# A change to a kernel

A Trainium2 kernel in raw Bass. Each change is traced through the code before it is run; then its result is given, and at the end why.

## The inputs

From the reference program:

~~~python
D_MODEL = 1024
BATCH = 1
SEQ = 256
DEPTH = 2
N_A_LAYERS = DEPTH // 2
N_B_LAYERS = DEPTH - N_A_LAYERS
D_FF = 2816
CHUNK = 128
GMLP_HALF = 2 * D_MODEL
GMLP_GROUPS = 16
GMLP_GROUP_DIM = GMLP_HALF // GMLP_GROUPS
N_HEADS = 8
QK_NOPE = 128
QK_ROPE = 64
V_DIM = 128
KV_RANK = 256
Q_RANK = 512
Q_BLOCK = 128
ROPE_THETA = 10000.0
RMS_EPS = 1e-6
LN_EPS = 1e-5
NEG_INF = -1e30
DEPTH_2 = 1
RET_HEADS = 4
RET_DK = 64
RET_DV = 128
RET_QK = RET_HEADS * RET_DK
RET_V = RET_HEADS * RET_DV
FOX_HEADS = 8
FOX_DH = 64
FOX_W = FOX_HEADS * FOX_DH
D_FF_2 = -(-8 * D_MODEL // (3 * 256)) * 256
ROPE_BASE = 10000.0
EPS = 1e-6
IN_SIZES = (RET_QK, RET_QK, RET_V, RET_V, FOX_W, FOX_W, FOX_W, FOX_HEADS, D_MODEL, D_MODEL)
IN_COLS = sum(IN_SIZES)
_drawn_inputs = setup_inputs
def setup_inputs(seed=0):
    out = dict(first_inputs(seed))
    for name, value in second_inputs(seed + 1).items():
        if name != "x":
            out[name + "_2"] = value
    return out
def setup_inputs(seed=0):
    import zlib
    import numpy as np
    out = dict(_drawn_inputs(seed))
    spreads = {}
    factors = {'ffn_post_g': 3.545,
     'mix_pre_g': 2.775,
     'gmlp_ln_g': 6.568,
     'gmlp_ln_b': 6.641,
     'gmlp_b_s': 4.179,
     'kv_norm_g': 4.416,
     'kv_a_norm_g': 4.601,
     'mla_q_norm_g': 8.0,
     'g_mix_2': 6.411,
     'g_ret_norm_2': 8.0,
     'g_fox_q_2': 8.0,
     'g_fox_k_2': 8.0,
     'g_ffn_2': 7.154}
    for name, (base, spread) in spreads.items():
        noise = np.random.default_rng([zlib.crc32(name.encode()), seed]).standard_normal(out[name].shape)
        drawn = base * np.exp(spread * noise) if base else spread * noise
        out[name] = __import__('jax').numpy.asarray(drawn.astype(out[name].dtype))
    for name, factor in factors.items():
        out[name] = (out[name] * factor).astype(out[name].dtype)
    return out
~~~

## The kernel

This version passes the check below. Parts that the changes do not touch are left out, as marked.

~~~python
from contextlib import ExitStack
import math
import numpy as np
import concourse.bass as bass
from concourse import mybir
ALU = mybir.AluOpType
ACT = mybir.ActivationFunctionType
AX_X = mybir.AxisListType.X
F32 = mybir.dt.float32
F32R = mybir.dt.float32r
I32 = mybir.dt.int32
P = 128
# ... lines 13 to 46 left out
def build(nc, a, out):
    S, D = a["x"].shape[1:]
# ... lines 49 to 51 left out
    FT = 256
    NF = F // FT
# ... lines 54 to 66 left out
    assert TT == 2 and KC == 8 and F % FT == 0 and GD == P and ROPE == 64 and a["w_ukv"].shape[1] == H * KVW
# ... lines 68 to 72 left out
    with ctx:
# ... lines 74 to 76 left out
        def sem(name):
            if name not in sems:
                sems[name] = ctx.enter_context(nc.semaphore(name))
            return sems[name]
# ... lines 81 to 85 left out
        hthi = sb("hthi", [P, 2, S], F32R)
        htlo = sb("htlo", [P, 2, S], F32R)
# ... lines 88 to 90 left out
        hid = sb("hid", [P, TT, FT])
# ... lines 92 to 100 left out
        ps = ctx.enter_context(nc.psum_tensor("ps", [P, 8, BANK], F32))
# ... lines 102 to 138 left out
        decay = view(o + 3840, HR, 3 * P)
        assert o + 5952 <= 16384
        upto, ones = hid[:, 0, 0:P], hid[:, 0, P:2 * P]
        gret = gpost[:, 1, 0:512]
        gqk = sb("gqk", [P, 2])
        f_high_low = whi[:, 4, 0:16 * KC].rearrange("p (c n) -> p c n", n=16)
        cos2, sin2 = sb("cos2", [P, TT, RH]), sb("sin2", [P, TT, RH])
        bfor = sb("bfor", [P, 8])
        logf, cum4 = view(o + 5888, 3, TT * 8), view(o + 5632, TT, P)
        cumt = cum4.rearrange("p t n -> p (t n)")
        f_t = cumt[0:16, :]
# ... lines 150 to 155 stand in the diff
        gain_rows = []
        row = 0
        for names, ap in (
            (("ffn00", "ffn01", "ffn10", "ffn11"), a["ffn_pre_g"].rearrange("l f (c p) -> (l f c) p", p=P)),
            (("mix0", "mix1"), a["mix_pre_g"].rearrange("l (c p) -> (l c) p", p=P)),
            (("kv",), a["kv_norm_g"].rearrange("(c p) -> c p", p=P)),
            (("mix2",), a["g_mix_2"][0].rearrange("(c p) -> c p", p=P)),
            (("ffn2",), a["g_ffn_2"][0].rearrange("(c p) -> c p", p=P)),
            (("kva",), a["kv_a_norm_g"].rearrange("(c p) -> c p", p=P)),
            (("q",), a["mla_q_norm_g"][0].rearrange("(c p) -> c p", p=P)),
            (("bs",), a["gmlp_b_s"][0]),
# ... lines 167 to 194 left out
        def after_ffn(k, following):
            post(k, 0, 0.5); post(k, 1, 0.5); pre(following, 0); pre(following, 1)
        def after_rows(k, following):
            post(k, 0, 1.0); post(k, 1, 1.0); pre(following, 0); pre(following, 1)
        pre("ffn00", 0); pre("ffn00", 1)
        after_ffn("ffn00", "mix0")
        root("ln", 1.0, LN_EPS, n=TT)
        after_rows("mix0", "ffn01")
        after_ffn("ffn01", "kv")
        root("kva", 1.0 / R_KV, RMS_EPS, n=TT)
        after_ffn("ffn10", "mix1")
        root("q0", 1.0 / R_Q, RMS_EPS); root("q1", 1.0 / R_Q, RMS_EPS)
        after_rows("mix1", "ffn11")
        after_ffn("ffn11", "mix2")
# ... lines 209 to 211 left out
        pre("ffn2", 0); pre("ffn2", 1)
# ... lines 213 to 245 left out
        def _(sp):
# ... lines 247 to 257 left out
            def gate_up(s, n, gate, up, col):
                load(s, n, (pair(s)[:, :, 0:FT], gate[:, 2 * s:2 * s + 2, bass.ds(col, FT)]),
                     (pair(s)[:, :, FT:2 * FT], up[:, 2 * s:2 * s + 2, bass.ds(col, FT)]))
# ... lines 261 to 270 left out
            def ffn_rest(w_gate, w_up, w_down, between=(), following=None, amid=None):
                gate, up, down = chunked(w_gate), chunked(w_up), chunked(w_down)
                if amid:
                    for s in range(4):
                        gate_up(s, take(s), gate, up, FT)
                    amid()
                for f in range(2):
                    rows(4 + f, take(4 + f), down, f)
                if not amid:
                    for s in range(4):
                        gate_up(s, take(s), gate, up, FT)
                ahead, behind = [n - 1 for n in use[:4]], [n - 1 for n in use[4:]]
                parts = len(between) + 1
                for part in range(parts):
                    with sp.Fori(1 + part * (NF - 2) // parts, 1 + (part + 1) * (NF - 2) // parts) as j:
                        for s in range(4):
                            gate_up(s, j + ahead[s], gate, up, j * FT + FT)
                        for f in range(2):
                            rows(4 + f, j + behind[f], down, j * 2 + f)
                    if part < len(between):
                        between[part]()
                for s in range(SLOTS):
                    use[s] += NF - 2
                xraw = extra(ffns[0])
                ffns[0] += 1
                for f in range(2):
                    for half in range(2):
                        cut = slice(half * BANK, (half + 1) * BANK)
                        sp.dma_start(xraw[:, f, cut], down[:, 2 * NF - 2 + f, cut]).then_inc(sem(f"end_in{f}"), 16)
                if following:
                    following()
            def ffn(w_gate, w_up, w_down, between=(), following=None):
                ffn_first(w_gate, w_up)
                ffn_rest(w_gate, w_up, w_down, between, following)
# ... lines 305 to 351 left out
            ffn_rest(a["ffn_w_gate"][0, 0], a["ffn_w_up"][0, 0], a["ffn_w_down"][0, 0],
# ... lines 353 to 379 left out
            ffn_rest(a["ffn_w_gate"][1, 0], a["ffn_w_up"][1, 0], a["ffn_w_down"][1, 0],
# ... lines 381 to 393 left out
            def mix2_tiles(first, last):
                for n in range(first, last):
# ... lines 396 to 463 left out
        def _(act):
            use = [0] * SLOTS
            seen = {}
            own = [0]
            def count(name, by=1):
                seen[name] = seen.get(name, 0) + by
                return seen[name]
            def high(s, n, gain=None, width=None, each=None):
# ... lines 472 to 480 left out
                else:
                    ins = nc.scalar.copy(whi[:, s, 0:width or UNIT], raw[:, s, 0:width or UNIT])
# ... lines 483 to 489 left out
            def following(gain=None, width=None):
                return lambda s: high(s, take(s), gain, width)
            def gated_tile(t, pre):
                nc.scalar.activation(hid[:, t, :], ps[:, 4 + t, 0:FT], ACT.Silu, scale=st(f"r_{pre}{t}")
                                     ).then_inc(sem("silu_done"), 1)
            def tile0():
                act.wait_ge(sem("tile0_done"), count("tile0_done"))
            def ffn_first(name, pre):
                more = following(name)
                act.wait_ge(*rooted(pre + "0"))
                tile0()
                gated_tile(0, pre)
                for s in range(3):
                    more(s)
                act.wait_ge(*rooted(pre + "1"))
                act.wait_ge(slot_used[3], use[3])
                gated_tile(1, pre)
# ... lines 507 to 513 stand in the diff
                    nc.scalar.copy(hthi[:].rearrange("p c n -> p (c n)"), ps[:, 6, :]).then_inc(sem("ht_high"), 1)
                def place_blocks(j):
                    act.wait_ge(sem("hid_blocks"), j + (turned + 1 - early))
                    for i in range(2):
                        for k in range(4):
                            out = hid_turned[32 * k:32 * k + 32, :].rearrange("p (ct i x) -> p i ct x", ct=4, i=4)[:, i]
                            ins = nc.scalar.copy(out, hid_blocks[32 * i:32 * i + 32, k * P:(k + 1) * P].rearrange(
                                "p (ct x) -> p ct x", ct=4))
                    ins.then_inc(sem("hid_turned"), 1)
                def turned_hidden(j):
                    act.wait_ge(sem("hid_direct"), j + (turned + 1 - early))
# ... lines 525 to 535 stand in the diff
                def tile(j, last=turned_hidden):
                    for s in range(3):
                        high(s, j + base[s], name)
                    act.wait_ge(slot_used[3], j + base[3])
                    for t in range(TT):
                        gated_tile(t, pre)
                    high(3, j + base[3], name)
                    if last is turned_hidden:
                        place_blocks(j)
                        act.wait_ge(slot_used[5], j + base[5])
                        turned_hidden(j)
                    for s in (4, 5):
# ... lines 548 to 556 stand in the diff
                for s in range(SLOTS):
                    use[s] += NF - 2
                n = count("ffns")
                xraw = extra(n - 1)
                for f in range(2):
                    act.wait_ge(sem(f"end_in{f}"), 32 * n)
                    nc.scalar.copy(xhi[:, f, :], xraw[:, f, :]).then_inc(sem("x_high"), 1)
                tile0()
                gated_tile(0, pre)
                turned_tile(0)
                last = slot_used[3], use[3]
                if then:
                    for s in range(2):
# ... lines 570 to 576 stand in the diff
                    return None
                then(2)
                return lambda: turned_tile(1), lambda: then(3)
            def latest(s):
                return slot_used[s], use[s]
            def squares(src, name, t, part):
                if sum_before[name]:
                    act.wait_ge(sem("sum_ready"), sum_before[name])
                nc.scalar.activation(sq_out[:, 0:src.shape[-1]] if part is None
                                     else sq_out[:, part * BANK:(part + 1) * BANK], src, ACT.Square,
                                     scale=square_scale.get(name, 1.0), accum_out=st("s_" + name)[:, part or 0:(part or 0) + 1]).then_inc(sem("sum_ready"), 1)
            def acc_squares(name, t, half):
# ... lines 589 to 591 left out
            def h_squares(name, t):
                count("h_new", 2)
                act.wait_ge(sem("h_new"), seen["h_new"])
                squares(h[:, t, :], f"{name}{t}", t, None)
            def flip_high(t, bank, at=0):
                act.wait_ge(sem("flip_full"), count("flip_full"))
                nc.scalar.copy(kthi[:, at:at + 4, t * P:(t + 1) * P], ps[:, bank, :].rearrange("p (c n) -> p c n", c=4)
# ... lines 599 to 639 left out
                def tile(i, par, more, first=False):
                    def evacuate(t):
                        return nc.scalar.activation(dst(t, i * 1024 + par * BANK), ps[:, 4 + 2 * par + t, :], func,
                                                    scale=st(f"r_{root}{t}"))
                    if first:
                        act.wait_ge(*rooted(root + "0"))
                        tile0()
                        evacuate(0)
                    for s in range(3):
                        more(s)
                    if first:
                        act.wait_ge(*rooted(root + "1"))
                    act.wait_ge(slot_used[3], i * 2 + (base[3] + par))
                    for t in range(1 if first else 0, TT):
                        ins = evacuate(t)
                    ins.then_inc(sem("wide_read"), 1)
                    more(3)
# ... lines 657 to 677 left out
            k = gain_col["ffn00"]
# ... lines 679 to 692 left out
            ffn_first("ffn00", "pre_ffn00")
# ... lines 694 to 699 left out
            rest = ffn_rest("ffn00", "pre_ffn00", following("mix0"), rotations)
            after_ffn("post_ffn00", "pre_mix0", rest)
            def spatial_weights():
                for r in range(GROUPS // 4):
                    act.wait_ge(sem("wst_full"), r + 1)
                    nc.scalar.copy(wst[:, 4 * r:4 * r + 4, :].rearrange("p g t -> p (g t)"), ps[:, r, :]
                                   ).then_inc(sem("wst_ready"), 1)
            wide(4, "mix0", "pre_mix0", ACT.Gelu_apprx_tanh, lambda t, c: vu[:, t, bass.ds(c, BANK)], following(), True,
                 spatial_weights)
            def place_mixed(n):
                act.wait_ge(sem("mix_blocks"), n)
                for i in range(2):
                    for k in range(4):
                        out = hid_turned[32 * k:32 * k + 32, :].rearrange("p (ct i x) -> p i ct x", ct=4, i=4)[:, i]
                        ins = nc.scalar.copy(out, hid_blocks[32 * i:32 * i + 32, k * P:(k + 1) * P].rearrange(
                            "p (ct x) -> p ct x", ct=4))
                ins.then_inc(sem("mix_placed"), 1)
            for r in range(GROUPS // 2):
                if r in MIX_BLOCKS:
# ... lines 719 to 721 left out
                    src = hid_turned
# ... lines 723 to 725 left out
                nc.scalar.copy(kthi[:, 2 * r:2 * r + 2, :].rearrange("p c n -> p (c n)"), src).then_inc(sem("flip_high"), 1)
# ... lines 727 to 733 left out
            after_rows("post_mix0", "pre_ffn01", done, following("ffn01"))
            ffn_first("ffn01", "pre_ffn01")
            highs([4, 5])
            rest = ffn_rest("ffn01", "pre_ffn01", following("kv", R_KV + ROPE))
            after_ffn("post_ffn01", "pre_kv", rest)
            more = following("ffn10")
# ... lines 740 to 757 left out
            nc.scalar.copy(kthi[:, 8:10, :].rearrange("p c n -> p (c n)"), ps[:, 6, :]).then_inc(sem("flip_high"), 1)
            act.wait_ge(sem("krt_full"), 1)
            for e in range(2):
                own = slice(64 * e, 64 * e + 64)
                nc.scalar.copy(krt2[own, e, :], ps[own, 7, 0:S]).then_inc(sem("krt_ready"), 1)
# ... lines 763 to 767 left out
            def keys_out(half):
                for b in range(2):
                    act.wait_ge(sem("knt_full"), 2 * half + b + 1)
                    nc.scalar.copy(knt[:, 4 * half + 2 * b:4 * half + 2 * b + 2, :].rearrange("p c n -> p (c n)"),
                                   ps[:, KEY_BANK[half] + b, :]).then_inc(sem("knt_ready"), 1)
# ... lines 773 to 779 left out
            rest = ffn_rest("ffn10", "pre_kv", following("mix1"))
# ... lines 781 to 805 left out
            def queries_out(half, b):
# ... lines 807 to 810 left out
                nc.scalar.copy(qnt[:, 4 * half + 2 * b:4 * half + 2 * b + 2, :].rearrange("p c n -> p (c n)"),
# ... lines 812 to 815 left out
            def queries_turned(r):
                act.wait_ge(sem("qrt_full"), r + 1)
                nc.scalar.copy(qrt[:, 2 * r:2 * r + 2, :].rearrange("p c n -> p (c n)"), ps[:, 0, :]
# ... lines 819 to 823 left out
            def exponentials(kind, scale_of, probs, turned_probs, sums_of, after=None):
                for i in range(H + 1):
# ... lines 826 to 832 left out
                    if i >= 1:
                        act.wait_ge(sem(kind + "_pt_full"), i)
                        nc.scalar.copy(turned_probs[:, (i - 1) % 2, :], ps[:, 6, 0:3 * P]
# ... lines 836 to 838 left out
            def outputs_high(i):
                act.wait_ge(sem("flip_full"), count("flip_full"))
                nc.scalar.copy(kthi[:, i:i + 2, :].rearrange("p c n -> p (c n)"), ps[:, 7, :]
# ... lines 842 to 858 left out
            after_rows("post_mix1", "pre_ffn11", done, following("ffn11"))
            ffn_first("ffn11", "pre_ffn11")
            highs([4, 5])
            rest = ffn_rest("ffn11", "pre_ffn11", following("mix2"))
# ... lines 863 to 865 left out
            nc.scalar.copy(f_high_low[:, :, 0:8], raw[:, 4, 0:8 * KC].rearrange("p (c n) -> p c n", c=KC)
# ... lines 867 to 869 left out
            more = following("mix2")
# ... lines 871 to 888 left out
            for n in range(1, 4):
# ... lines 890 to 904 left out
                if n == 2:
                    act.wait_ge(*f_done)
                    nc.scalar.copy(f_t, ps[0:16, 0, 0:S]).then_inc(sem("f_read"), 1)
# ... lines 908 to 917 left out
            for r in range(2):
                act.wait_ge(sem("rqk_full"), r + 1)
                nc.scalar.copy(rqk_t[:, 2 * r:2 * r + 2, :].rearrange("p c n -> p (c n)"), ps[:, r, :]
# ... lines 921 to 949 left out
            def fox_probs(i):
                act.wait_ge(sem("fox_pt_full"), i + 1)
                nc.scalar.copy(pt2_sb[:, i % 2, :], ps[:, 6, 0:3 * P]).then_inc(sem("fox_pt_ready"), 1)
            def flip_high_pair(c, bank):
                act.wait_ge(sem("flip_full"), count("flip_full"))
                nc.scalar.copy(kthi[:, c:c + 2, :].rearrange("p c n -> p (c n)"), ps[:, bank, :]
# ... lines 956 to 1007 left out
            after_rows(None, "pre_ffn2", None, following("ffn2"))
            ffn_first("ffn2", "pre_ffn2")
            highs([4, 5])
            ffn_rest("ffn2", "pre_ffn2")
        @block.vector
        def _(dve):
            use = [0] * SLOTS
            seen = {}
            own = [0]
            def count(name, by=1):
                seen[name] = seen.get(name, 0) + by
                return seen[name]
# ... lines 1020 to 1047 left out
            def following(gain=None, width=None):
                return lambda s: low(s, take(s), gain, width)
            def gated_tile(t, pre, n):
                dve.wait_ge(sem("silu_done"), n)
                nc.vector.scalar_tensor_tensor(out=hid[:, t, :], in0=ps[:, 4 + t, FT:2 * FT], scalar=st(f"r_{pre}{t}"),
                                               in1=hid[:, t, :], op0=ALU.mult, op1=ALU.mult
                                               ).then_inc(sem("hid_ready"), 1)
            def hid_turn(n):
                dve.wait_ge(sem("hid_ready"), n)
                for t in range(TT):
                    out = hid_blocks.rearrange("p (j c t x) -> p t c j x", j=4, c=2, t=2)[0:64, t]
                    ins = nc.vector.transpose(out, hid[0:64, t, :].rearrange("p (c j x) -> p c j x", c=2, j=4))
                ins.then_inc(sem("hid_blocks"), 1)
            def hid_direct():
                for i in range(2, 4):
                    for j in range(4):
                        ins = nc.vector.transpose(
                            hid_turned[32 * j:32 * j + 32, :].rearrange("p (c t i x) -> p i c t x", c=2, t=2, i=4)[:, i],
                            hid[32 * i:32 * i + 32, :, :].rearrange("p t (c j x) -> p j c t x", c=2, j=4)[:, j])
                ins.then_inc(sem("hid_direct"), 1)
            def ffn_first(name, pre):
                more = following(name)
                count("tile0_done")
                gated_tile(0, pre, count("silu_done"))
                for s in range(3):
# ... lines 1073 to 1078 stand in the diff
                    dve.wait_ge(sem("ht_high"), b_ht + j + 1)
                    nc.vector.tensor_tensor(htlo[:].rearrange("p c n -> p (c n)"), ps[:, 6, :],
                                            f32(hthi[:]).rearrange("p c n -> p (c n)"), ALU.subtract
                                            ).then_inc(sem("ht_low"), 1)
                def turned_hidden(j):
                    dve.wait_ge(sem("ht_high"), j + (b_ht + 1))
                    nc.vector.tensor_tensor(htlo[:].rearrange("p c n -> p (c n)"), hid_turned,
                                            f32(hthi[:]).rearrange("p c n -> p (c n)"), ALU.subtract
                                            ).then_inc(sem("ht_low"), 1)
                def turned_tile(t):
# ... lines 1089 to 1095 stand in the diff
                        nc.vector.tensor_tensor(htlo[:, f, cut], ps[:, 6 + f, 0:P], f32(hthi[:, f, cut]),
                                                ALU.subtract).then_inc(sem("ht_low"), 1)
                def tile(j, turned=turned_hidden):
                    for s in range(3):
                        low(s, j + base[s], name)
                    for t in range(TT):
                        gated_tile(t, pre, j * 2 + (b + t + 1))
                    if turned is turned_hidden:
                        hid_turn(j * 2 + (b + 2))
                    low(3, j + base[3], name)
                    if turned is turned_hidden:
                        hid_direct()
                        turned_hidden(j)
                    for s in (4, 5):
# ... lines 1110 to 1118 stand in the diff
                for s in range(SLOTS):
                    use[s] += NF - 2
                count("silu_done", 2 * (NF - 2))
                n = count("ffns")
                xraw = extra(n - 1)
                for f in range(2):
                    dve.wait_ge(sem("x_high"), 2 * n - 1 + f)
                    nc.vector.tensor_tensor(xlo[:, f, :], xraw[:, f, :], f32(xhi[:, f, :]), ALU.subtract
# ... lines 1127 to 1132 stand in the diff
                        then(s)
                gated_tile(1, pre, count("silu_done"))
                count("ht_high", NF + 2)
                if not then:
                    turned_tile(1)
                    return None
                then(2)
                return lambda: turned_tile(1), lambda: then(3)
            def acc(t):
                return ps[:, 2 * t:2 * t + 2, :].rearrange("p a b -> p (a b)")
            def latest(s):
                return slot_used[s], use[s]
# ... lines 1145 to 1250 left out
            k = gain_col["ffn00"]
# ... lines 1252 to 1263 left out
            ffn_first("ffn00", "pre_ffn00")
# ... lines 1265 to 1289 left out
            rest = ffn_rest("ffn00", "pre_ffn00", following("mix0"), lambda: reduced(0.0, red))
# ... lines 1291 to 1331 left out
            def turn_mixed(r):
                dve.wait_ge(sem("mixed"), r + 1)
                for t in range(TT):
                    out = hid_blocks.rearrange("p (j c t x) -> p t c j x", j=4, c=2, t=2)[0:64, t]
# ... lines 1336 to 1338 left out
            def direct_mixed(r):
                for i in range(2, 4):
                    for j in range(4):
                        ins = nc.vector.transpose(
                            hid_turned[32 * j:32 * j + 32, :].rearrange("p (c t i x) -> p i c t x", c=2, t=2, i=4)[:, i],
# ... lines 1344 to 1346 left out
            def low_mixed(r):
                dve.wait_ge(sem("flip_high"), count("flip_high"))
                nc.vector.tensor_tensor(ktlo[:, 2 * r:2 * r + 2, :].rearrange("p c n -> p (c n)"), hid_turned,
# ... lines 1350 to 1370 left out
            after_rows("post_mix0", 1, done, following("ffn01"))
            ffn_first("ffn01", "pre_ffn01")
            lows([4, 5])
            rest = ffn_rest("ffn01", "pre_ffn01", following("kv", R_KV + ROPE))
            after_ffn("post_ffn01", 2, rest)
            more = following("ffn10")
# ... lines 1377 to 1402 left out
            def values_out(half, done):
                dve.wait_ge(*done)
                nc.vector.tensor_copy(v_mla[:, :, half * 512:(half + 1) * 512], ps[:, VALUE_BANK[half]:VALUE_BANK[half] + 2, :]
                                      ).then_inc(sem("v_read"), 1)
            v_done = latest(UKV[1])
            more(0)
            for t in range(TT):
                gated_tile(t, "pre_kv", count("silu_done"))
# ... lines 1411 to 1418 left out
            rest = ffn_rest("ffn10", "pre_kv", following("mix1"))
# ... lines 1420 to 1495 left out
            after_rows("post_mix1", 4, done, following("ffn11"))
            ffn_first("ffn11", "pre_ffn11")
            lows([4, 5])
            rest = ffn_rest("ffn11", "pre_ffn11", following("mix2"))
# ... lines 1500 to 1686 left out
            after_rows(None, None, done, following("ffn2"))
            ffn_first("ffn2", "pre_ffn2")
            lows([4, 5])
            ffn_rest("ffn2", "pre_ffn2")
# ... lines 1691 to 1700 left out
        def _(pe):
            use = [0] * SLOTS
            seen = {}
            def count(name, by=1):
                seen[name] = seen.get(name, 0) + by
                return seen[name]
            def product(dst, lhs, rhs, first, last):
                nc.tensor.matmul(dst, lhs[0], rhs[0], start=first, stop=False)
                nc.tensor.matmul(dst, lhs[0], rhs[1], start=False, stop=False)
                return nc.tensor.matmul(dst, lhs[1], rhs[0], start=False, stop=last)
# ... lines 1711 to 1713 left out
            def ht(c, t):
                return hthi[:, c, t * P:t * P + P], htlo[:, c, t * P:t * P + P]
# ... lines 1716 to 1732 left out
            def flip_h(k, t, amid=None):
                def renewed(b):
                    if b and amid:
                        amid()
# ... lines 1737 to 1754 left out
            def opening(k, n_of, width=BANK, bank=4, between=None):
                base = seen["kt_ready"] - 2
# ... lines 1757 to 1778 left out
            def row_half(s, c, t, half, first, last):
                rhs = slot(s, lambda x: x[:, half * BANK:(half + 1) * BANK])
                return product(ps[:, 2 * t + half, :], kt(c, t), rhs, first, last)
            def row_chunk(s, c, t, first, last):
                for half in range(2):
                    ins = row_half(s, c, t, half, first, last)
                return ins
            def row_unit(slots, c, last):
                s = slots[c]
                made(s, take(s))
                for t in range(TT):
                    ins = row_chunk(s, c, t, c == 0, last)
# ... lines 1791 to 1808 left out
                            ins = row_half(slots[c], c, t, half, False, c == chunks - 1)
                            if t and half:
                                ins.then_inc(slot_used[slots[c]], 1)
                        if half == 0:
                            ins.then_inc(sem("acc_half"), 1)
                    if t == 0:
                        ins.then_inc(sem("tile0_done"), 1)
            def hid_turn(bank, t, at):
                for c in range(2):
                    ins = nc.tensor.transpose(ps[:, bank, at(c):at(c) + P], hid[:, t, c * P:(c + 1) * P], ident[:])
                return ins
            def ffn_first(k):
# ... lines 1821 to 1827 stand in the diff
                    rhs = slot(4 + f, lambda x: x[:, half * BANK:(half + 1) * BANK])
                    return product(ps[:, 2 * t + half, :], ht(f, t), rhs, first and f == 0, False)
                def down_chunk(f, t, first=False):
                    for half in range(2):
                        ins = down_half(f, t, half, first)
                    return ins
                def down(j, first=False):
                    pe.wait_ge(sem("ht_low"), j + (b_ht + 1))
                    for f in range(2):
                        made(4 + f, j + base[4 + f])
                        for t in range(TT):
                            ins = down_chunk(f, t, first)
# ... lines 1840 to 1846 left out
                                          k == 0, k == KC - 1)
                        if t:
                            ins.then_inc(slot_used[s], 1)
                    return ins
                pe.wait_ge(sem("hid_ready"), b + 1)
                gate_up(1, 0)
                if amid:
                    amid()
                if flip_free:
                    pe.wait_ge(*flip_free)
                def hid_flip(j):
                    pe.wait_ge(sem("hid_ready"), b + 2 * j + 2)
# ... lines 1859 to 1871 stand in the diff
                    down(j - 1)
                last, n = NF - 1, count("ffns")
                def last_half(t, half):
                    cut = slice(half * BANK, (half + 1) * BANK)
                    for f in range(2):
                        if t and not half:
                            pe.wait_ge(sem("ht_low"), b_ht + NF + 1 + f)
                        ins = product(ps[:, 2 * t + half, :], ht(f, t), (xhi[:, f, cut], xlo[:, f, cut]), False, f == 1)
                    return ins
                pe.wait_ge(sem("hid_ready"), b + 2 * last)
                gate_up(last, 0).then_inc(sem("tile0_done"), 1)
# ... lines 1883 to 1891 stand in the diff
                last_half(0, 0).then_inc(sem("acc_half"), 1)
                last_half(0, 1).then_inc(sem("tile0_done"), 1)
                pe.wait_ge(sem("hid_ready"), b + 2 * NF)
                for c in range(2):
                    ins = nc.tensor.transpose(ps[:, 6 + c, 0:P], hid[:, 1, c * P:(c + 1) * P], ident[:])
                ins.then_inc(sem("hid_full"), 1)
                for f in range(2):
                    down_chunk(f, 1).then_inc(slot_used[4 + f], 1)
                last_half(1, 0).then_inc(sem("acc_half"), 1)
                if following:
                    flip_h(following, 0)
                last_half(1, 1).then_inc(sem("down_done"), 1)
# ... lines 1904 to 1910 stand in the diff
                def tile(i, par, first=False):
                    pe.wait_ge(sem("wide_read"), i * 2 + (b + par + 1))
                    if first:
                        opening(k, lambda s: base[s])
                    else:
                        tile_product(lambda s: i * 2 + (base[s] + par), bank=4 + 2 * par)
                tile(0, 0, k is not None)
                tile(0, 1)
                if between:
                    between()
                with pe.Fori(1, pairs) as i:
# ... lines 1922 to 1928 left out
                    nc.tensor.matmul(ps[:, 0, 0:P], fg[:, 1, 0:P], fg[:, 1, 0:P], start=True, stop=True)
            pe.wait_ge(sem("warm_ready"), 1)
            warm(7)
            pe.wait_ge(sem("ident_made"), 1)
            pe.wait_ge(sem("early_in"), 16)
            nc.tensor.transpose(ps[:, 5, 0:early_rows], grow[0:early_rows, :], ident[0:early_rows, 0:early_rows]
                                ).then_inc(sem("gcol_full"), 1)
            flip_h(0, 0, lambda: warm(2))
            warm(10)
            pe.wait_ge(sem("gcol_ready"), 1)
            ffn_first(0)
# ... lines 1940 to 1946 stand in the diff
                    turn(r, lambda c: ws_sb[:, 4 * r + c, :]).then_inc(sem("wst_full"), 1)
            wide(4, 1, spatial_weights)
            pe.wait_ge(sem("v_ready"), TT)
            pe.wait_ge(sem("wide_read"), 2 + 7)
            pe.wait_ge(sem("wst_ready"), 4)
            def spatial(r):
                for g in (2 * r, 2 * r + 1):
                    ins = nc.tensor.matmul(ps[:, 4 + r % 2, (g % 2) * S:(g % 2) * S + S], wst[:, g, :],
                                           v_sb[:, :, g * GD:(g + 1) * GD], start=True, stop=True)
                ins.then_inc(sem("spatial_full"), 1)
            def gmlp_out(r):
# ... lines 1958 to 1966 left out
            kt_base = seen["kt_ready"]
# ... lines 1968 to 1987 left out
            ffn_rest(3)
# ... lines 1989 to 2007 left out
            def keys_values(half):
                units = UKV[2 * half:2 * half + 2]
                for s in units:
                    made(s, take(s))
                for b in range(2):
                    if half:
                        pe.wait_ge(sem("krt_ready"), 4)
                    for e in range(2):
                        at_ = (2 * b + e) * KVW
                        for c, s in enumerate(units):
                            ins = product(ps[:, KEY_BANK[half] + b, e * S:(e + 1) * S], slot(s, lambda x: x[:, at_:at_ + P]), kt(8 + c),
                                          c == 0, c == 1)
                    ins.then_inc(sem("knt_full"), 1)
                if half:
                    pe.wait_ge(sem("knt_ready"), 2)
                for t in range(TT):
                    for c, s in enumerate(units):
                        ins = product(ps[:, VALUE_BANK[half] + t, :], kt(8 + c, t),
                                      slot(s, lambda x: x.rearrange("p (h n) -> p h n", h=4)[:, :, P:2 * P]), c == 0, c == 1)
# ... lines 2027 to 2033 stand in the diff
            opening(4, lambda s: use[s], between=lambda: flip_latent(0))
            for s in range(4):
                take(s)
            flip_latent(1)
            latent_kt = seen["kt_ready"] - 2
            def q_rope(half):
                units = UQ[4 * half:4 * half + 4]
                def chunk(c, t):
                    return product(rope_at(half, t), kt(c, t),
                                   slot(units[c], lambda x: x[:, 0:4 * QW].rearrange("p (h n) -> p h n", h=4)[:, :, P:QW]),
                                   c == 0, c == 3)
# ... lines 2045 to 2122 left out
            kt_mla = seen["kt_ready"]
# ... lines 2124 to 2145 left out
            end_rows(WO, H, 5, seen["kt_ready"])
            ffn_first(5)
            ffn_rest(6)
# ... lines 2149 to 2286 left out
            def fox_filler(i):
# ... lines 2288 to 2293 left out
                if i == 7:
                    pe.wait_ge(sem("kt_ready"), seen["kt_ready"])
# ... lines 2296 to 2310 left out
            fox_kt = seen["kt_ready"]
# ... lines 2312 to 2337 left out
            ffn_rest()
# ... lines 2339 to 2353 left out
~~~

## The check

Each version is built for the chip and then run in the instruction-level simulator with its race detector on. The run must end, and the outputs must be finite and agree with the reference within bounds. A version can fail by a data race, a semaphore race, a deadlock, NaN or inf, wrong values, a read of memory that it has not written, or a refusal by the build. The simulator fills memory that was never written with NaN and refuses most reads of bytes that still belong to an earlier tile. The race detector takes semaphore waits and drains, with what follows from them, as order. Queue order serves between TensorE's matmuls and transposes, except in the row-tile case below; on another engine it does not order a compute instruction's write after an earlier compute instruction's read, whatever the distance. It also counts as data races, when nothing orders them, two engines on one PSUM bank and 32-partition quadrant, reads included; two matmuls from different row tiles of one tiling mode into one bank and quadrant; and two Pool instructions in which different Q7 cores both read or both write the same 16 partitions, the cores being counted from each operand's start partition. A wait on an engine's compute instruction covers its earlier compute instructions. Most reads of SBUF or PSUM bytes last written under another tensor's name are refused, padding included.

## Change 1, to the kernel above

~~~diff
--- before.py
+++ after.py
@@ -150,6 +150,7 @@
         def extra(k):
             return view(1152 if k < 2 else 5248, 2, UNIT)
         hid_blocks, hid_turned = sq_out[:, 0:TT * FT], sq_out[:, TT * FT:2 * TT * FT]
+        first_turns = {"ffn00": 1, "ffn01": 0, "ffn10": 1, "ffn11": 0, "ffn2": 0}
         MIX_BLOCKS = (2, 4, 6)
         xhi, xlo = (x[:, 8:16, :].rearrange("p (f c) n -> p f (c n)", f=2) for x in (kthi, ktlo))
         gain_col = {}
@@ -507,7 +508,7 @@
                 more(3)
             def ffn_rest(name, pre, then=None, amid=None):
                 base, b = [n - 1 for n in use], seen.get("hid_full", 0)
-                early = 2 if amid else 1
+                early = first_turns[name]
                 turned = seen.get("hid_turned", 0)
                 def first_hidden(j=0):
                     act.wait_ge(sem("hid_full"), b + j + 1)
@@ -525,11 +526,22 @@
                     act.wait_ge(sem("hid_turned"), j + (turned + 1 - early))
                     nc.scalar.copy(hthi[:].rearrange("p c n -> p (c n)"), hid_turned).then_inc(sem("ht_high"), 1)
                 def turned_tile(t):
-                    act.wait_ge(sem("hid_full"), b + early + 1 + t)
                     cut = slice(t * P, (t + 1) * P)
                     if t == 0:
-                        nc.scalar.copy(hthi[:, :, cut], ps[:, 6, 0:2 * P].rearrange("p (c n) -> p c n", c=2)
+                        act.wait_ge(sem("end_blocks"), n)
+                        for i in range(2):
+                            for k in range(4):
+                                out = hid_turned[32 * k:32 * k + 32, 0:FT].rearrange("p (c i x) -> p i c x", c=2, i=4)[:, i]
+                                ins = nc.scalar.copy(out, hid_blocks[32 * i:32 * i + 32, k * 64:(k + 1) * 64].rearrange(
+                                    "p (c x) -> p c x", c=2))
+                        ins.then_inc(sem("end_placed"), 1)
+                        act.wait_ge(sem("end_placed"), n)
+                        act.wait_ge(sem("end_direct"), n)
+                        act.wait_ge(sem("end_free"), n)
+                        nc.scalar.copy(hthi[:, :, cut], hid_turned[:, 0:FT].rearrange("p (c n) -> p c n", c=2)
                                        ).then_inc(sem("ht_high"), 1)
+                    else:
+                        act.wait_ge(sem("hid_full"), b + early + 1)
                     for f in range(2 * t):
                         act.wait_ge(*latest(4 + f))
                         nc.scalar.copy(hthi[:, f, cut], ps[:, 6 + f, 0:P]).then_inc(sem("ht_high"), 1)
@@ -548,9 +560,13 @@
                         high(s, j + base[s])
                     if last is first_hidden:
                         first_hidden(j)
-                first_hidden()
+                if early:
+                    first_hidden()
+                else:
+                    place_blocks(0)
+                    turned_hidden(0)
                 if amid:
-                    tile(1, first_hidden)
+                    tile(1)
                     amid()
                 with act.Fori(2 if amid else 1, NF - 1) as j:
                     tile(j)
@@ -570,7 +586,7 @@
                         then(s)
                 act.wait_ge(*last)
                 gated_tile(1, pre)
-                count("hid_full", early + 2)
+                count("hid_full", early + 1)
                 count("hid_turned", NF - 1 - early)
                 if not then:
                     turned_tile(1)
@@ -1073,6 +1089,9 @@
                     more(s)
                 gated_tile(1, pre, count("silu_done"))
                 more(3)
+                if not first_turns[name]:
+                    hid_turn(seen["silu_done"])
+                    hid_direct()
             def ffn_rest(name, pre, then=None, amid=None):
                 base, b, b_ht = [n - 1 for n in use], seen["silu_done"] - 2, seen.get("ht_high", 0)
                 def first_hidden(j=0):
@@ -1089,7 +1108,7 @@
                     dve.wait_ge(sem("ht_high"), b_ht + NF + t)
                     cut = slice(t * P, (t + 1) * P)
                     if t == 0:
-                        nc.vector.tensor_tensor(htlo[:, :, cut], ps[:, 6, 0:2 * P].rearrange("p (c n) -> p c n", c=2),
+                        nc.vector.tensor_tensor(htlo[:, :, cut], hid_turned[:, 0:FT].rearrange("p (c n) -> p c n", c=2),
                                                 f32(hthi[:, :, cut]), ALU.subtract).then_inc(sem("ht_low"), 1)
                     for f in range(2 * t):
                         dve.wait_ge(sem("ht_high"), b_ht + NF + 1 + f)
@@ -1110,9 +1129,12 @@
                         low(s, j + base[s])
                     if turned is first_hidden:
                         first_hidden(j)
-                first_hidden()
+                if first_turns[name]:
+                    first_hidden()
+                else:
+                    turned_hidden(0)
                 if amid:
-                    tile(1, first_hidden)
+                    tile(1)
                     amid()
                 with dve.Fori(2 if amid else 1, NF - 1) as j:
                     tile(j)
@@ -1127,6 +1149,16 @@
                                             ).then_inc(sem("x_low"), 1)
                 count("tile0_done")
                 gated_tile(0, pre, count("silu_done"))
+                dve.wait_ge(sem("hid_ready"), seen["silu_done"])
+                nc.vector.transpose(hid_blocks[0:64, 0:FT].rearrange("p (j c x) -> p c j x", j=4, c=2),
+                                    hid[0:64, 0, :].rearrange("p (c j x) -> p c j x", c=2, j=4)
+                                    ).then_inc(sem("end_blocks"), 1)
+                for i in range(2, 4):
+                    for j in range(4):
+                        ins = nc.vector.transpose(
+                            hid_turned[32 * j:32 * j + 32, 0:FT].rearrange("p (c i x) -> p i c x", c=2, i=4)[:, i],
+                            hid[32 * i:32 * i + 32, 0, :].rearrange("p (c j x) -> p j c x", c=2, j=4)[:, j])
+                ins.then_inc(sem("end_direct"), 1)
                 turned_tile(0)
                 if then:
                     for s in range(2):
@@ -1821,7 +1853,7 @@
                 opening(k, lambda s: use[s])
                 for s in range(4):
                     take(s)
-            def ffn_rest(following=None, flip_free=None, down_free=None, amid=None, early=1):
+            def ffn_rest(following=None, flip_free=None, down_free=None, amid=None, early=0):
                 b, b_ht = seen.get("hid_ready", 0), seen.get("ht_low", 0)
                 base = [n - 1 for n in use[:4]] + [n + (1 if amid else 0) for n in use[4:]]
                 def down_half(f, t, half, first=False):
@@ -1859,13 +1891,13 @@
                     for t in range(TT):
                         ins = hid_turn(6, t, lambda c: c * S + t * P)
                     ins.then_inc(sem("hid_full"), 1)
-                hid_flip(0)
+                if early:
+                    hid_flip(0)
+                pe.wait_ge(sem("hid_ready"), b + 2)
                 gate_up(1, 1)
                 if down_free:
                     pe.wait_ge(*down_free)
                 down(0, first=True)
-                if early == 2:
-                    hid_flip(1)
                 with pe.Fori(2, NF - 1) as j:
                     pe.wait_ge(sem("hid_ready"), j * 2 + b)
                     tile_product(lambda s: j + base[s])
@@ -1883,9 +1915,8 @@
                 pe.wait_ge(sem("ht_low"), last + b_ht)
                 for f in range(2):
                     made(4 + f, last - 1 + base[4 + f])
-                    down_chunk(f, 0)
-                pe.wait_ge(sem("hid_ready"), b + 2 * last + 1)
-                hid_turn(6, 0, lambda c: c * P).then_inc(sem("hid_full"), 1)
+                    ins = down_chunk(f, 0)
+                ins.then_inc(sem("end_free"), 1)
                 gate_up(last, 1)
                 pe.wait_ge(sem("ht_low"), b_ht + NF)
                 pe.wait_ge(sem("x_low"), 2 * n)
@@ -1904,7 +1935,7 @@
                 for s in range(SLOTS):
                     use[s] += NF - 1
                 count("hid_ready", 2 * NF)
-                count("hid_full", early + 2)
+                count("hid_full", early + 1)
                 count("ht_low", NF + 2)
             def wide(pairs, k=None, between=None):
                 base, b = list(use), seen.get("wide_read", 0)
@@ -1940,7 +1971,7 @@
             pe.wait_ge(sem("late_in"), 16 * (len(gain_rows) - 1))
             late = row - early_rows
             nc.tensor.transpose(ps[:, 7, 0:late], grow_late[0:late, :], ident[0:late, 0:late]).then_inc(sem("gcol_full"), 1)
-            ffn_rest(1, early=2)
+            ffn_rest(1, early=first_turns["ffn00"])
             def spatial_weights():
                 pe.wait_ge(sem("ws_masked"), 1)
                 for r in range(GROUPS // 4):
@@ -2027,7 +2058,7 @@
                         if t == TT - 1:
                             ins.then_inc(slot_used[s], 1)
             keys_values(0)
-            ffn_rest(flip_free=(sem("knt_ready"), 4), down_free=(sem("v_read"), 2), following=4, amid=lambda: keys_values(1))
+            ffn_rest(flip_free=(sem("knt_ready"), 4), down_free=(sem("v_read"), 2), following=4, amid=lambda: keys_values(1), early=first_turns["ffn10"])
             def flip_latent(t):
                 pe.wait_ge(sem("qlat_ready"), t + 1)
                 flip(t, lambda c, t: qlat[:, t, c * P:(c + 1) * P], (6 + t,))
~~~

### Trace

1. Hunks in order.
 - A table `first_turns`: 1 for ffn00 and ffn10, 0 for ffn01, ffn11, ffn2.
 - ACT `ffn_rest`: `early` comes from the table. `turned_tile(0)` takes the tile from `hid_blocks`/`hid_turned` instead of PSUM bank 6, with new semaphores end_blocks, end_placed, end_direct, end_free. The prologue and `tile(1)` change, and the hid_full total becomes early+1.
 - DVE `ffn_first`: adds `hid_turn` and `hid_direct` where the table has 0. DVE `turned_tile(0)` reads `hid_turned`. The prologue and `tile(1)` change, and nine transposes are added at the end.
 - PE: `hid_flip(0)` is conditional, `hid_flip(1)` is removed, a wait for b+2 is added, the last tile-0 transpose and its wait are removed, and end_free is added. The totals and three call arguments change.

2. Turned-tile counts, NF = 2816/256 = 11. With early=0 the turned tiles are j=0..9, ten of them. `count("hid_turned", NF - 1 - early)` gives 10. The wait `j + (turned + 1 - early)` is turned+1 at j=0, turned+6 at j=5, turned+10 at j=9. DVE raises hid_blocks and hid_direct once per tile, and the first increment comes in `ffn_first`. With early=1 the tiles are j=1..9, nine: at j=1 the wait is turned+1, at j=9 turned+9. For ffn00, `tile(1)` is now turned on both ACT and DVE, and the loop starts at 2. ffn10 runs `Fori(1, 10)`. All totals match.

3. hid_full: PE raises it once in `hid_flip(0)` when early=1, and once for tile 1 at the end. ACT waits b+1 at the start and `b + early + 1` at the end: b+2 for early=1, b+1 for early=0. Both sides add early+1. ht_high makes 10 increments, then the eleventh from `turned_tile(0)`, then two more, which is NF+2 = 13. DVE's `b_ht + NF + t` at t=0 is 11. Both agree.

4. Is a start of ffn01 with early=0 ordered on `sq_out`? DVE's `hid_turn(seen["silu_done"])` waits for its own hid_ready. Each gated tile raises it once, after a wait on silu_done, so ACT's squares issued before that Silu are covered, and so are DVE's earlier accesses. `hid_direct` follows under the same wait. ACT's `place_blocks(0)` waits hid_blocks; `turned_hidden(0)` waits hid_direct and hid_turned. Between `ffn_first` and `ffn_rest` stand only `highs`/`lows`. The write of hthi at j=0 has PE's reads in the previous FFN before it: ACT's `tile0()` wait covers PE work that follows them. No gap appears there.

5. Does ACT overwrite `hid` before DVE has transposed it? Tile 1's Silu comes after ACT's `turned_hidden(0)`, which waited hid_direct; the last of the eight direct transposes carries that increment and covers `hid_turn`. At the last tile, ACT has waited hid_direct for j=9. The dropped PE read of hid tile 0 needs no ordering now.

6. PE prologue with early=0. `hid_flip(0)` had held the wait for b+2; the added `pe.wait_ge(sem("hid_ready"), b + 2)` stands before `gate_up(1, 1)` writes bank 5, so the readers of bank 5 are done. `down(0)` waits ht_low b_ht+1, which DVE's `turned_hidden(0)` raises after ht_high. Neither needs `gate_up(1, 1)`, so no cycle. At j=2, PE waits hid_ready b+4, made by tile 1, and `down(1)` waits b_ht+2; both come from DVE's tile 1.

7. The end: layout. DVE puts `hid[32i+x, c*128+32j+a]` at `hid_blocks[32i+a, j, c, x]` for i=0,1; j=3 takes columns 192..255. ACT copies `[32i:32i+32, k*64:(k+1)*64]` viewed (c x) to `hid_turned[32k:32k+32]` at c, i, x, column c*128+32i+x. The direct transposes fill i=2,3, columns 64..127 of each c. All 256 columns are written before reading, and the (c n) view gives tile 0's transpose for both chunks. Operands are fp32 in SBUF, 32×32 blocks, one tensor input each; start partitions are multiples of 32.

8. The end: hazards. Before writing `hid_blocks`, DVE waits its own hid_ready at the full count, which covers its subtract of j=9 that read `hid_turned`. That subtract had waited ht_high, so ACT's place and copy of j=9 are done. ACT's place waits end_blocks n, which covers the same subtract. ACT and DVE write disjoint columns. The copy to hthi waits end_placed, end_direct and end_free. DVE's subtract waits ht_high b_ht+11, which carries all three. Each semaphore rises once per FFN with n=1..5 and has one incrementing instruction site.

9. Is hthi's tile-0 half free? PE increments end_free on the last product of `down_chunk(f, 0)` for f=1, after f=0; matmuls complete in order by the Trainium skill's TensorE page. Both halves' reads with t=0 are over. The t=1 reads come later and use the other 128 columns. PE reaches end_free after ht_low last+b_ht, already raised by j=9, so ACT and PE do not wait in a ring.

10. The removed PE wait `b + 2 * last + 1` stood before `gate_up(last, 1)`. That product writes bank 5, whose previous readers finish at b+2*last, waited before `gate_up(last, 0)`. The closing transposes into banks 6 and 7 still wait b+2*NF. Bank 6 now has no reader near the end before them.

11. After the FFN ACT's squares rewrite `sq_out`. The squares of the accumulators follow acc_half, which PE raises after waiting ht_low b_ht+NF, the increment of DVE's subtract that read `hid_turned`. This closes the write-after-read.

12. ffn00's `tile(1)` writes `hid_blocks` and `hid_turned` before `amid` (`rotations`, `reduced(0.0, red)`) instead of after it. ACT's wait there is `slot_used[5], 1 + base[5]`, i.e. the first use of slot 5 in `down(0)`, which runs without tile 1 being turned. Could `red` or the angles lie in `sq_out`? The lines that place them are left out, and the printed ones show no such overlap. This remains unproved.

13. Weighing: the riskiest new access is ACT's write of hthi tile 0 from `hid_turned`, closed by `act.wait_ge(sem("end_free"), n)` with end_placed and end_direct. Counts and layouts agree, and the only residual is the unseen home of the rotation scratch. The version is expected to pass.

Verdict before the run: it passes the check (chance of passing: 77 in 100).

### Result

The version passed the check.

## Why change 1 passed

A near version failed with a data race:

~~~text
RaceCondition: Single-core race (core 0)
WRITE(hthi) without proper synchronization with prior op READ(hthi) which is PE instruction #766, but this WRITE is only synchronized with PE instructions through #761.
Prior Instruction I-5538 :  PE Matmult out=[dt.float32@ps_set+512:[[4096, 128], [1, 512]]] in=[dt.float32r@wlo_set+4608:[[6144, 128], [1, 512]], dt.float32r@hthi_set:[[512, 128], [1, 128]]] start_tensor_calc=False stop_tensor_calc=False tile_size=(128, 128) tile_position=(0, 0) 
Current Instruction I-1954 : ACT TensorCopy wait:S[end_direct]>=1 out=[dt.float32r@hthi_set:[[512, 128], [256, 2], [1, 128]]] in=[dt.float32@sq_out_set+512:[[1024, 128], [1, 256]]]  update:S[ht_high]++1
~~~

From that version to this one:

~~~diff
--- before.py
+++ after.py
@@ -538,4 +538,5 @@
                         act.wait_ge(sem("end_placed"), n)
                         act.wait_ge(sem("end_direct"), n)
+                        act.wait_ge(sem("end_free"), n)
                         nc.scalar.copy(hthi[:, :, cut], hid_turned[:, 0:FT].rearrange("p (c n) -> p c n", c=2)
                                        ).then_inc(sem("ht_high"), 1)
@@ -1915,5 +1916,6 @@
                 for f in range(2):
                     made(4 + f, last - 1 + base[4 + f])
-                    down_chunk(f, 0)
+                    ins = down_chunk(f, 0)
+                ins.then_inc(sem("end_free"), 1)
                 gate_up(last, 1)
                 pe.wait_ge(sem("ht_low"), b_ht + NF)
~~~

The easiest place to break was ACT's write of the t=0 columns of `hthi` in `turned_tile(0)`. In the old code ACT first waited on `hid_full`. PE raised it with the tile-0 transpose, after both `down_chunk(f, 0)` calls, so the wait also covered their reads of `hthi`. The change removes that transpose and takes the tile from DVE, so `end_blocks`, `end_placed` and `end_direct` say nothing about those reads. `act.wait_ge(sem("end_free"), n)`, raised after `down_chunk(1, 0)`, restores the order.

The near version lacks only this pair. Its message names an ACT write of both 128-column t=0 parts of `hthi_set`, after `S[end_direct]>=1`. The unordered PE read is #766, while the order reaches only #761. That matmul writes `ps_set+512` and reads `wlo_set+4608` (4·1024+512, slot 4, half 1) and `hthi_set` at offset 0: the second half of `down_chunk(0, 0)` for tile 9.

The deciding rule, from the task's check and shown by the message, is that an overwrite on another engine must be semaphore-ordered after the read. The Trainium skill's architecture page likewise says engines synchronize only through semaphores. PE's in-order completion, from the Trainium skill's TensorE page, makes one increment cover the earlier chunks.

The trace in hindsight. The forecast was right. Step 9 decided it: `end_free` follows the last t=0 product of f=1, and the near version's message is exactly the race that this wait closes. Step 8 lists the three waits before the copy correctly. One count in step 1 is wrong, without effect on the verdict: on PE two call arguments change (`ffn00` and `ffn10`), and the third edit is the default `early=0` in the signature of `ffn_rest`. Recounted: 10 turned tiles for early 0 and 9 for early 1, 13 `ht_high` increments, and nine transposes at the end. Step 11 rests on left-out lines for `acc_half` before the squares. Step 12 leaves the place of the `ffn00` rotation scratch open. The pass settles both doubts for the checker; no chip run is shown.

To carry over. When a cross-engine transpose is replaced by another path, check what the removed semaphore wait also ordered, here the matmul reads of the buffer about to be overwritten, and find the wait that now does so.
